# A change to a kernel

A Trainium2 kernel in raw Bass. Each change is traced through the code before it is run; then its result is given, and at the end why.

## The inputs

From the reference program:

~~~python
D_MODEL = 1024
BATCH = 1
SEQ = 512
DEPTH = 2
DEC_BATCH = 8
DEC_SEQ = 16
PAST_LEN = 512
CHUNK = 64
N_META = 16
N_MIXERS = 2
N_GLA = (DEPTH + 1) // 2
N_CONV = DEPTH // 2
GLA_HEADS = 4
GLA_DK = D_MODEL // 2 // GLA_HEADS
GLA_DV = D_MODEL // GLA_HEADS
GLA_HK = GLA_HEADS * GLA_DK
GLA_HV = GLA_HEADS * GLA_DV
GLA_GATE_RANK = 16
GLA_TAU = 16.0
GLA_IN = 2 * GLA_HK + 2 * GLA_HV + GLA_GATE_RANK
CONV_W = 3
D_FF = 2816
EPS = 1e-6
kernel_name = "hybrid_gla_shortconv_convffn_stream_step"
_drawn_inputs = setup_inputs
def setup_inputs(seed: int = 0) -> dict:
    key = jax.random.key(seed)
    ks = jax.random.split(key, 24)
    def nrm(k, shape, scale):
        return jax.random.normal(k, shape, jnp.float32) * scale
    D, F2 = D_MODEL, 2 * D_FF
    return {
        "x_prompt": nrm(ks[0], (BATCH, SEQ, D), 1.0),
        "x_sample": nrm(ks[1], (DEC_BATCH, DEC_SEQ, D), 1.0),
        "state_gla": nrm(ks[2], (N_GLA, DEC_BATCH, GLA_HEADS, GLA_DK, GLA_DV), 1.0),
        "cache_conv": nrm(ks[3], (N_CONV, DEC_BATCH, CONV_W - 1, D), 1.0),
        "cache_ffn": nrm(ks[4], (DEPTH, DEC_BATCH, CONV_W - 1, F2), 1.0),
        "meta": nrm(ks[5], (N_META, D), 1.0),
        "norm_mix": 1.0 + nrm(ks[6], (DEPTH, D), 0.05),
        "norm_ffn": 1.0 + nrm(ks[7], (DEPTH, D), 0.05),
        "norm_final": 1.0 + nrm(ks[8], (D,), 0.05),
        "gla_w_in": nrm(ks[9], (N_GLA, D, GLA_IN), D ** -0.5),
        "gla_w_gate_up": nrm(ks[10], (N_GLA, GLA_GATE_RANK, GLA_HK), GLA_GATE_RANK ** -0.5),
        "gla_b_gate": nrm(ks[11], (N_GLA, GLA_HK), 0.1),
        "gla_head_gain": 1.0 + nrm(ks[12], (N_GLA, GLA_HEADS, GLA_DV), 0.05),
        "gla_w_out": nrm(ks[13], (N_GLA, GLA_HV, D), GLA_HV ** -0.5),
        "sc_w_in": nrm(ks[14], (N_CONV, D, 3 * D), D ** -0.5),
        "sc_conv_w": nrm(ks[15], (N_CONV, CONV_W, D), CONV_W ** -0.5),
        "sc_w_out": nrm(ks[16], (N_CONV, D, D), D ** -0.5),
        "ffn_w_up": nrm(ks[17], (DEPTH, D, F2), D ** -0.5),
        "ffn_conv_w": nrm(ks[18], (DEPTH, CONV_W, F2), CONV_W ** -0.5),
        "ffn_conv_b": nrm(ks[19], (DEPTH, F2), 0.01),
        "ffn_w_down": nrm(ks[20], (DEPTH, D_FF, D), D_FF ** -0.5),
    }
def setup_inputs(seed=0):
    import zlib
    import numpy as np
    out = dict(_drawn_inputs(seed))
    spreads = {}
    factors = {'ffn_conv_b': 5.579}
    for name, (base, spread) in spreads.items():
        noise = np.random.default_rng([zlib.crc32(name.encode()), seed]).standard_normal(out[name].shape)
        drawn = base * np.exp(spread * noise) if base else spread * noise
        out[name] = __import__('jax').numpy.asarray(drawn.astype(out[name].dtype))
    for name, factor in factors.items():
        out[name] = (out[name] * factor).astype(out[name].dtype)
    return out
~~~

## The kernel

This version passes the check below. Parts that the changes do not touch are left out, as marked.

~~~python
import concourse.bass as bass
from concourse import mybir
F32 = mybir.dt.float32
F32R = mybir.dt.float32r
U8 = mybir.dt.uint8
I32 = mybir.dt.int32
ALU = mybir.AluOpType
ACT = mybir.ActivationFunctionType
AX = mybir.AxisListType
P = 128
D = 1024
KT = D // P
PROMPT = 16 + 512
SEQS, SLEN = 8, 16
SAMPLE = SEQS * SLEN
TOK = PROMPT + SAMPLE
HALF = TOK // 2
HP = PROMPT // 2
HEADS, DV = 4, 256
CH = 128
NCH = PROMPT // CH
TAIL = NCH * CH
FF = 2816
FT = FF // P
ZT = 2 * FT
PADDED = 2 + PROMPT + SEQS * (2 + SLEN)
SB = 2 + PROMPT
SW = 2 + SLEN
YN = PADDED - 2
LAST = PROMPT
ZW = LAST + (1 + SEQS) * SW
BANK = 512
RING = 4
TAU = 16.0
LEVELS = [1, 2, 4, 8, 16, 32, 64]
N_UNITS = 2 * HEADS + 16 + 8 + 2 * (ZT + FT) + 24 + 8
GROUPS = FT // 2
TRIPS = (GROUPS - 3) // 2
RING_TURNS = 3
MIX_G = 4
C_NORM, C_BGATE, C_GAIN = 0, 40, 44
C_SCW, C_FFN = 52, 76
C_CCACHE = C_FFN + 2 * ZT * 4
C_EVEN = C_CCACHE + KT * 16
C_ODD, C_EPS = C_EVEN + 1, C_EVEN + 2
N_PAR = C_EVEN + 3
class SlotPlan:
    def __init__(self):
        self.used = [0] * RING
        self.next = 0
        self.steps = {}
    def straight(self, *names):
        for name in names:
            p = self.next % RING
            self.steps[name] = (p, self.used[p], 0)
            self.used[p] += 1
            self.next += 1
    def loop(self, names, trips):
        per = [0] * RING
        where = [(self.next + j) % RING for j in range(len(names))]
        for p in where:
            per[p] += 1
        seen = [0] * RING
        for name, p in zip(names, where):
            self.steps[name] = (p, self.used[p] + seen[p], per[p])
            seen[p] += 1
        for p in range(RING):
            self.used[p] += trips * per[p]
        self.next += len(names)
    def at(self, name, i=0):
        p, base, per = self.steps[name]
        return p, (base + per * i if per else base)
# ... lines 73 to 92 left out
    for layer in range(2):
# ... lines 94 to 115 left out
def build(nc, x_in, w_in, wgd_in, wgu_in, par_in, reset_in, mask_in, s0_in, zc_in,
          y_out, sp_out, ss_out, zl_out, cl_out):
    slots = plan_slots()
    base = (nc.sbuf_base + 31) // 32 * 32
    at = [base]
    def sb(name, shape, dt=F32, offset=None, size=None):
        if offset is not None:
            return nc.alloc_sbuf_tensor_at(name, shape, dt, offset=offset)
        n = 4
        for d in shape[1:]:
            n *= d
        t = nc.alloc_sbuf_tensor_at(name, shape, dt, offset=at[0])
        at[0] += (n + 31) // 32 * 32
        return t
# ... lines 130 to 138 left out
    par = sb("par", [P, N_PAR])
    rstd = sb("rstd", [P, TOK])
# ... lines 141 to 151 left out
    AT = sb("AT", [P, HEADS, TOK])
    spare = at[0]
    osq = sb("osq", [P, 2, TOK])
    dec = sb("dec", [P, HEADS, 13])
    gla_end = at[0]
    reset = sb("reset", [P, TOK], offset=AT_at)
    gd = sb("gd", [32, TOK], offset=AT_at + T4)
# ... lines 159 to 168 left out
    mask = mask_words[:, :].bitcast(U8).rearrange("p (l t) -> p l t", l=8)
    s0 = sb("s0", [P, 2, SEQS, DV], offset=xh_at)
    snew = sb("snew", [P, 2, SEQS, DV], offset=xh_at + 16384)
    o32 = sb("o32", [P, 2, TOK], offset=xh_at + 32768)
    osum = sb("osum", [P, TOK], offset=xh_at + 32768 + 2 * T4)
    chain = sb("chain", [P, 5, DV], offset=b_at)
    kd = sb("kd", [P, 7, P], offset=b_at + 5120)
    oh = sb("oh", [P, KT, TOK], F32R, offset=sr_at)
    ol = sb("ol", [P, KT, TOK], F32R, offset=qk_at)
    at[0] = qk_at
    gh = sb("gh", [P, 4, TOK], F32R)
    gl = sb("gl", [P, 4, TOK], F32R)
    assert at[0] <= sr_at
    at[0] = sr_at
    y = sb("y", [P, 2, PADDED])
    sg = sb("sg", [P, PADDED])
    hh = sb("hh", [P, TOK])
    cg = sb("cg", [P, TOK])
    bg = sb("bg", [P, 2, TOK])
    assert at[0] <= b_at
    at[0] = b_at
    sq = sb("sq", [P, KT, TOK])
    zc = sb("zc", [P, 2 * ZT, 16])
    zl = sb("zl", [P, 2 * ZT, 18])
    cl = sb("cl", [P, KT, 18])
    zp = sb("zp", [P, 4, ZW])
    at[0] = max(at[0], gla_end)
    assert at[0] <= nc.sbuf_top
    ps = nc.alloc_psum_tensor("ps", [P, RING, 2 * BANK], F32)
    names = ["par_in", "gla_in", "wgd_done", "hi_done", "lo_done", "units_used", "consts",
             "xs_hi", "xs_lo", "sq_done", "sum_done", "std_done", "soft_done", "mask_in", "d_done", "e_done",
             "lev_done", "r_silu", "dec_done", "chain_stored", "osq_done", "osum_done", "o_done", "x_back",
             "zc_in", "pads_in", "y_done", "zl_saved", "gate_silu", "g_done", "cpads_in", "cy_done",
             "cl_saved", "out_done", "written", "tables_out"]
    sem = {n: nc.alloc_semaphore(n) for n in names}
    filled = [nc.alloc_semaphore(f"filled{i}") for i in range(RING)]
    freed = [nc.alloc_semaphore(f"freed{i}") for i in range(RING)]
    landed = [nc.alloc_semaphore(f"landed{i}") for i in range(RING)]
    x_in_s = [nc.alloc_semaphore(f"x_in{i}") for i in range(KT)]
    snew_stored = [nc.alloc_semaphore(f"snew_stored{i}") for i in range(2)]
    s0_in_s = [nc.alloc_semaphore(f"s0_in{i}") for i in range(2)]
    def two(ap):
        return ap.rearrange("p (h t) -> p h t", h=2)
    def slot(p, n=HALF):
        return ps[:, p, :].rearrange("p (h t) -> p h t", h=2)[:, :, 0:n]
    def blocks(ap, n):
        return ap.rearrange("p (n t) -> p n t", t=n)
    def norm_col(n, m):
        return par[:, C_NORM + 8 * n + m:C_NORM + 8 * n + m + 1]
    block = nc.Block()
    block.__enter__()
    @block.sync
    def _(sp):
        sp.dma_start(raw[:, 0, :, :], w_in[0]).then_inc(landed[0], 16)
        sp.dma_start(par[:, :], par_in).then_inc(sem["par_in"], 16)
        for k in range(KT):
            sp.dma_start(x[:, k, :], x_in[:, k, :]).then_inc(x_in_s[k], 16)
            if k % 2 and k // 2 + 1 < RING:
                sp.dma_start(raw[:, k // 2 + 1, :, :], w_in[k // 2 + 1]).then_inc(landed[k // 2 + 1], 16)
        with sp.Fori(0, N_UNITS // RING - 1) as i:
            for j in range(RING):
                sp.wait_ge(sem["lo_done"], RING * i + j + 1)
                sp.dma_start(raw[:, j, :, :], w_in[bass.ds(RING * i + (RING + j), 1)]
                             .rearrange("u p m n -> p (u m) n")).then_inc(landed[j], 16)
    @block.gpsimd
    def _(pool):
        pool.memset(ones[:, :], 1.0)
        pool.memset(ident[:, :], 0.0)
        pool.drain()
        pool.affine_select(out=ident[:, :], in_=ident[:, :], compare_op=ALU.not_equal, fill=1.0, base=0,
                           pattern=[[-1, P]], channel_multiplier=1).then_inc(sem["consts"], 1)
        def low(j, done):
            pool.wait_ge(sem["hi_done"], done)
            pool.tensor_tensor(wl[:, j, :, :], raw[:, j, :, :], wh[:, j, :, :].bitcast(F32),
                               ALU.subtract).then_inc(sem["lo_done"], 1)
        pool.wait_ge(sem["lo_done"], 1)
        for j in range(1, RING):
            low(j, j + 1)
        with pool.Fori(0, N_UNITS // RING - 1) as i:
            for j in range(RING):
                low(j, RING * i + (RING + j + 1))
    @block.tensor
    def _(pe):
        unit = [0]
        def open_slot(step, i=0):
            p, n = slots.at(step, i)
            if not (isinstance(n, int) and n == 0):
                pe.wait_ge(freed[p], n)
            return p
        def copied(step):
            p, n = slots.at(step)
            pe.wait_ge(freed[p], n + 1)
        def weights(n_ready):
            pe.wait_ge(sem["lo_done"], n_ready)
        def project(step, hi, lo, n_ready, ring, cut, i=0, release=1, before=None):
            p = open_slot(step, i)
            weights(n_ready)
# ... lines 266 to 276 left out
            mm.then_inc(filled[p], 1)
        def project_down(step, f0, n_ready, rings, i=0, release=1, g_count=None):
            weights(n_ready)
            pe.wait_ge(sem["g_done"], g_count)
# ... lines 281 to 290 left out
        def norm_sum(n):
            p = open_slot(("norm", n))
            pe.wait_ge(sem["sum_done"], n + 1)
            src = osq[:, 0, :] if n == 0 else hh
            for c, a in ((0, 0), (BANK, HALF)):
                mm = pe.matmul(ps[:, p, c:c + HALF], ones[:, :], src[:, a:a + HALF], start=True, stop=True)
            mm.then_inc(filled[p], 1)
        n_unit = 0
        def x_ready(n):
            return lambda k: pe.wait_ge(sem["xs_lo"], KT * n + k + 1)
        pe.wait_ge(sem["consts"], 1)
        for h in range(HEADS):
# ... lines 303 to 340 left out
        starts = [c * CH for c in range(NCH)] + [TAIL, PROMPT]
        def to_tokens(step, src, release=0):
            p = open_slot(step)
            for t, a in enumerate(starts):
                mm = pe.transpose(ps[:, p, t * P:(t + 1) * P], src[:, a:a + P], ident[:, :])
                if t == 0 and release:
                    mm.then_inc(sem["units_used"], release)
            mm.then_inc(filled[p], 1)
        def value(kind, h, e):
            nonlocal n_unit
            project((kind, h, e), xh, xl, n_unit + 1, n_unit % RING, HALF)
            n_unit += 1
        def transpose_v(h, e):
            copied(("v", h, e))
            to_tokens(("vT", h, e), stage[:, e, :])
# ... lines 356 to 370 left out
        def transpose_k(h):
            pe.wait_ge(sem["lev_done"], 9 * h + 8)
            to_tokens(("kT", h), qk[:, 2 * h, :], release=1 if h == 0 else 0)
        def update(h, j, n, lhsT, rhs):
            p, _ = slots.at(("U", h, j))
            return pe.matmul(ps[:, p, n * DV:(n + 1) * DV], lhsT, rhs, start=True, stop=True,
                             skip_group_check=True), p
# ... lines 378 to 415 left out
                def mm_o(a, z, lhsT, rhs, start, stop):
                    return pe.matmul(ps[:, p, a:z], lhsT, rhs, start=start, stop=stop, skip_group_check=True)
# ... lines 418 to 434 left out
        for m in range(KT):
            project(("w_out", m), oh, ol, n_unit + 1, n_unit % RING, HALF, release=1 if m else 0,
                    before=(lambda k: k % 2 or pe.wait_ge(sem["o_done"], k // 2 + 1)) if m == 0 else None)
            n_unit += 1
        g_before = 0
        for layer in range(2):
            if layer == 1:
# ... lines 442 to 456 left out
                g_before += 2 * MIX_G
            def z_units(g, i=0, release=1, norm=None):
                nonlocal n_unit
                for j in range(4):
                    u = n_unit + j
                    project(("z", layer, g, j), xh, xl, 12 * i + (u + 1), u % RING, HP, i=i,
                            release=release if j == 0 else 1,
                            before=x_ready(norm) if norm is not None and j == 0 else None)
                    if norm is not None and j == 1:
                        norm_sum(norm)
                n_unit += 4
            def down_units(g, count, i=0, release=1):
                nonlocal n_unit
                u = n_unit
                project_down(lambda m: ("down", layer, g, m), 2 * (g % 2), 12 * i + (u + 2),
                             [u % RING, (u + 1) % RING], i=i, release=release, g_count=count)
                n_unit += 2
            z_units(0, release=2 if layer else 1, norm=1 + 2 * layer)
            z_units(1)
            with nc.Fori(0, TRIPS, engines=[mybir.EngineType.PE], hint_back_edge=True) as i:
                for g in range(2):
                    down_units(g, 4 * i + (g_before + 2 * g + 2), i=i)
                    z_units(2 + g, i=i, release=2)
            n_unit += 12 * (TRIPS - 1)
            down_units(8, g_before + 18)
            z_units(10, release=2)
            down_units(9, g_before + 20)
            down_units(10, g_before + 22, release=2)
            g_before += FT
        norm_sum(4)
        assert n_unit == N_UNITS
    @block.vector
    def _(dve):
        def take(step, i=0):
            p, n = slots.at(step, i)
            dve.wait_ge(filled[p], n + 1)
            return p
        def split_low(n, m):
            dve.wait_ge(sem["xs_hi"], KT * min(n, 3) + m + 1)
            dve.scalar_tensor_tensor(out=xl[:, m, :], in0=x[:, m, :], scalar=norm_col(n, m),
                                     in1=xh[:, m, :].bitcast(F32), op0=ALU.mult,
                                     op1=ALU.subtract).then_inc(sem["xs_lo"], 1)
        def sum_squares(n):
            dve.wait_ge(sem["sq_done"], KT * (n + 1))
            src, out = (sq0, osq[:, 0, :]) if n == 0 else (sq, hh[:, :])
            dve.tensor_reduce(out, src[:, :, :].rearrange("p k t -> p t k"), AX.X,
                              ALU.add).then_inc(sem["sum_done"], 1)
        def invert_std(n):
            dve.wait_ge(sem["std_done"], n + 1)
            dve.reciprocal(rstd[:, :], rstd[:, :])
            dve.drain()
        def update_x(steps, n):
            for m in range(KT):
                p = take(steps(m))
                dve.tensor_tensor(two(x[:, m, :]), slot(p), two(x[:, m, :]), ALU.add).then_inc(freed[p], 1)
                if m and n < 4:
                    split_low(n, m - 1)
            if n < 4:
                split_low(n, KT - 1)
            sum_squares(n)
        dve.wait_ge(sem["hi_done"], 1)
        dve.tensor_tensor(wl[:, 0, :, :], raw[:, 0, :, :], wh[:, 0, :, :].bitcast(F32),
                          ALU.subtract).then_inc(sem["lo_done"], 1)
        dve.wait_ge(sem["par_in"], 16)
        for m in range(KT):
            split_low(0, m)
        sum_squares(0)
        dve.wait_ge(sem["gla_in"], 48)
        dve.tensor_copy(wgd[:, :, 0:16], wgd_raw[:, :, :])
        dve.drain()
        dve.tensor_tensor(wgd[:, :, 16:32], wgd_raw[:, :, :], wgd[:, :, 0:16].bitcast(F32),
                          ALU.subtract).then_inc(sem["wgd_done"], 1)
        invert_std(0)
        def take_kq(h):
            p = take(("k", h))
            dve.tensor_tensor(two(qk[:, 2 * h, :]), slot(p), two(rstd[:, :]), ALU.mult).then_inc(freed[p], 1)
            p = take(("q", h))
            dve.scalar_tensor_tensor(out=two(qk[:, 2 * h + 1, :]), in0=slot(p), scalar=float(P) ** -0.5,
                                     in1=two(rstd[:, :]), op0=ALU.mult, op1=ALU.mult).then_inc(freed[p], 1)
        take_kq(0)
        p = take("gate_down")
        dve.tensor_tensor(two(gd[:, :]), slot(p)[0:32], two(rstd[0:32, :]), ALU.mult).then_inc(freed[p], 1)
        for h in range(HEADS):
            p = take(("gate_up", h))
            dve.tensor_scalar(two(pre[:, h, :]), slot(p), par[:, C_BGATE + h:C_BGATE + h + 1], None,
                              ALU.add).then_inc(freed[p], 1)
        take_kq(1)
        dve.wait_ge(sem["soft_done"], 1)
        dve.scalar_tensor_tensor(out=pre[:, :, :], in0=pre[:, :, :], scalar=0.0, in1=soft[:, :, :],
                                 op0=ALU.min, op1=ALU.subtract)
        dve.drain()
        for h in range(HEADS):
            dve.tensor_tensor_scan(b[:, h, :], reset[:, :], pre[:, h, :], 0.0, ALU.mult, ALU.add)
        dve.drain()
        take_kq(2)
        take_kq(3)
        def width(t):
            return TOK if LEVELS[t] < SLEN else TAIL
        def distance(h, t):
            if t < 7:
# ... lines 557 to 559 left out
                dve.tensor_tensor(blocks(dE[:, t % 2, 0:w], 2 * m), bb, ref,
                                  ALU.subtract).then_inc(sem["d_done"], 1)
                return
            for a, z, m in ((0, TAIL, CH), (TAIL, TOK, SLEN)):
                bb = blocks(b[:, h, a:z], m)
                ref = bb[:, :, m - 1:m].to_broadcast([P, (z - a) // m, m])
                last = dve.tensor_tensor(blocks(dE[:, t % 2, a:z], m), ref, bb, ALU.subtract)
            last.then_inc(sem["d_done"], 1)
        def decayed(h, t):
            dve.wait_ge(sem["e_done"], 9 * h + t + 1)
            k, q = qk[:, 2 * h, :], qk[:, 2 * h + 1, :]
            if t < 7:
                m, w = LEVELS[t], width(t)
                for src, part in ((k, slice(0, m)), (q, slice(m, 2 * m))):
                    last = dve.tensor_tensor(blocks(lev[:, t % 2, 0:w], 2 * m)[:, :, part],
                                             blocks(dE[:, t % 2, 0:w], 2 * m)[:, :, part],
                                             blocks(src[:, 0:w], 2 * m)[:, :, part], ALU.mult)
            else:
                src = k if t == 7 else q
                last = dve.tensor_tensor(src, src, dE[:, t % 2, :], ALU.mult)
            last.then_inc(sem["lev_done"], 1)
        def keep(h, lv):
            p = take(("A", h, lv))
            w = TOK if lv == 0 else width(lv - 1)
            dve.copy_predicated(AT[:, h, 0:w], mask[:, lv, 0:w], ps[:, p, 0:w]).then_inc(freed[p], 1)
        def take_value(kind, h, e):
            if kind == "v" and h:
                dve.wait_ge(sem["r_silu"], 2 * (h - 1) + e + 1)
            if kind == "r":
                take(("vT", h, e))
            p = take((kind, h, e))
            dve.tensor_tensor(two(stage[:, e, :]), slot(p), two(rstd[:, :]), ALU.mult).then_inc(freed[p], 1)
        for h in range(HEADS):
            dve.memset(AT[:, h, :], 0.0)
            distance(h, 0)
            distance(h, 1)
            decayed(h, 0)
            if h == 0:
                dve.wait_ge(sem["mask_in"], 16)
            for n, (kind, e) in enumerate((("v", 0), ("v", 1), ("r", 0), ("r", 1))):
                take_value(kind, h, e)
                dve.drain()
                keep(h, 2 * n)
                if n < 3:
                    distance(h, 2 * n + 2)
                decayed(h, 2 * n + 1)
                dve.drain()
                keep(h, 2 * n + 1)
                if n < 3:
                    distance(h, 2 * n + 3)
                decayed(h, 2 * n + 2)
            dve.drain()
        def finish(h):
            p, n = slots.at(("head_norm", h))
            dve.wait_ge(freed[p], n + 1)
            dve.reciprocal(osq[:, 0, :], osq[:, 0, :])
            dve.drain()
            dve.tensor_tensor(o32[:, :, :], o32[:, :, :],
                              osq[:, 0:1, :].to_broadcast([P, 2, TOK]), ALU.mult)
            dve.drain()
            dve.tensor_copy(oh[:, 2 * h:2 * h + 2, :], o32[:, :, :])
            dve.drain()
            dve.tensor_tensor(ol[:, 2 * h:2 * h + 2, :], o32[:, :, :],
                              oh[:, 2 * h:2 * h + 2, :].bitcast(F32), ALU.subtract).then_inc(sem["o_done"], 1)
        for h in range(HEADS):
            dve.wait_ge(sem["dec_done"], h + 1)
            if h:
                dve.wait_ge(sem["chain_stored"], 16 * h)
            p = take(("U", h, 0))
            dve.tensor_copy(chain[:, 0, :], ps[:, p, 0:DV])
            dve.drain()
            for c in range(1, NCH):
                ins = dve.scalar_tensor_tensor(out=chain[:, c, :], in0=chain[:, c - 1, :],
                                               scalar=dec[:, h, c:c + 1], in1=ps[:, p, c * DV:(c + 1) * DV],
                                               op0=ALU.mult, op1=ALU.add)
                if c == NCH - 1:
                    ins.then_inc(freed[p], 1)
                dve.drain()
            dve.wait_ge(s0_in_s[h % 2], 16 * (h // 2 + 1))
            if h >= 2:
                dve.wait_ge(snew_stored[h % 2], 16)
            for s in range(SEQS):
                n = s % 4
                if n == 0:
                    p = take(("U", h, 1 + s // 4))
                ins = dve.scalar_tensor_tensor(out=snew[:, h % 2, s, :], in0=s0[:, h % 2, s, :],
                                               scalar=dec[:, h, 5 + s:6 + s], in1=ps[:, p, n * DV:(n + 1) * DV],
                                               op0=ALU.mult, op1=ALU.add)
                if n == 3:
                    ins.then_inc(freed[p], 1)
            p = take(("U", h, 3))
            dve.scalar_tensor_tensor(out=chain[:, 4, :], in0=chain[:, 3, :], scalar=dec[:, h, 4:5],
                                     in1=ps[:, p, 0:DV], op0=ALU.mult, op1=ALU.add).then_inc(freed[p], 1)
            if h:
                finish(h - 1)
            for e in range(2):
                p = take(("o", h, e))
                dve.wait_ge(sem["osq_done"], 2 * h + e + 1)
                if e == 0:
                    dve.drain()
                dve.scalar_tensor_tensor(out=o32[:, e, :], in0=ps[:, p, 0:TOK],
                                         scalar=par[:, C_GAIN + 2 * h + e:C_GAIN + 2 * h + e + 1],
                                         in1=sr[:, 2 * h + e, :], op0=ALU.mult,
                                         op1=ALU.mult).then_inc(freed[p], 1)
            dve.tensor_tensor(osum[:, :], osq[:, 0, :], osq[:, 1, :], ALU.add).then_inc(sem["osum_done"], 1)
        dve.memset(zp[:, :, 0:2], 0.0)
        finish(HEADS - 1)
        dve.wait_ge(sem["x_back"], 16)
        update_x(lambda m: ("w_out", m), 1)
        def convolve(src, out, w_col, bias):
            dve.tensor_scalar(out, src[:, 0:YN], w_col(0), w_col(3) if bias else None, ALU.mult,
                              ALU.add if bias else ALU.bypass)
            for j in (1, 2):
                dve.drain()
                last = dve.scalar_tensor_tensor(out=out, in0=src[:, j:j + YN], scalar=w_col(j), in1=out,
                                                op0=ALU.mult, op1=ALU.add)
            return last
        def gate_hidden(gate, f):
            up = y[:, 1, :]
            dve.tensor_tensor(hh[:, 0:PROMPT], gate[0][:, 0:PROMPT], up[:, 0:PROMPT], ALU.mult)
            dve.tensor_tensor(blocks(hh[:, PROMPT:TOK], SLEN), gate[1],
                              blocks(up[:, SB:PADDED], SW)[:, :, 0:SLEN], ALU.mult)
            dve.drain()
            dve.tensor_copy(gh[:, f, :], hh[:, :])
            dve.drain()
            dve.tensor_tensor(gl[:, f, :], hh[:, :], gh[:, f, :].bitcast(F32),
                              ALU.subtract).then_inc(sem["g_done"], 1)
        def take_padded(p, zi, factor, cut):
            if cut == HP:
                dve.tensor_tensor(zp[:, zi, 2:SB].rearrange("p (h t) -> p h t", h=2), slot(p, HP),
                                  factor[:, 0:PROMPT].rearrange("p (h t) -> p h t", h=2), ALU.mult)
            else:
                dve.tensor_tensor(zp[:, zi, 2:2 + cut], ps[:, p, 0:cut], factor[:, 0:cut], ALU.mult)
                dve.tensor_tensor(zp[:, zi, 2 + cut:SB], ps[:, p, BANK:BANK + PROMPT - cut],
                                  factor[:, cut:PROMPT], ALU.mult)
            a = BANK + PROMPT - cut
            dve.tensor_tensor(blocks(zp[:, zi, SB:PADDED], SW)[:, :, 2:SW], blocks(ps[:, p, a:a + SAMPLE], SLEN),
                              blocks(factor[:, PROMPT:TOK], SLEN), ALU.mult).then_inc(freed[p], 1)
        def z_unit(step, layer, z, j, i=0):
            zz = z + layer * ZT
            p = take(step, i)
            if not (isinstance(z, int) and zz < 4):
                dve.wait_ge(sem["zl_saved"], zz - 3)
            take_padded(p, j, rstd, HP)
            dve.drain()
            dve.wait_ge(sem["pads_in"], zz + 1)
            def col(c):
                return par[:, bass.ds(zz * 4 + (C_FFN + c), 1)]
            convolve(zp[:, j, :], y[:, j % 2, 0:YN], col, True).then_inc(sem["y_done"], 1)
        def group(layer, g, z0, i=0, f_count=None):
            for j in range(4):
                z_unit(("z", layer, g, j), layer, z0 + j, j, i)
                if j % 2:
                    dve.drain()
                    dve.wait_ge(sem["gate_silu"], f_count + (j + 1) // 2)
                    gate_hidden((sg[:, :], blocks(sg[:, SB:PADDED], SW)[:, :, 0:SLEN]), 2 * (g % 2) + j // 2)
        def down(layer, g, i=0):
            for m in range(KT):
                p = take(("down", layer, g, m), i)
                dve.tensor_tensor(two(x[:, m, :]), slot(p), two(x[:, m, :]), ALU.add).then_inc(freed[p], 1)
            dve.drain()
        def mixer():
            dve.wait_ge(sem["zl_saved"], ZT)
            for g in range(MIX_G + 1):
                if g < MIX_G:
                    for e in range(2):
                        E = 2 * g + e
                        dve.drain()
                        p = take(("mix", g, 3 * e))
                        dve.tensor_tensor(two(bg[:, e, :]), slot(p), two(rstd[:, :]),
                                          ALU.mult).then_inc(freed[p], 1)
                        p = take(("mix", g, 3 * e + 1))
                        dve.tensor_tensor(two(cg[:, :]), slot(p), two(rstd[:, :]), ALU.mult).then_inc(freed[p], 1)
                        dve.drain()
                        dve.tensor_tensor(cg[:, :], cg[:, :], rstd[:, :], ALU.mult)
                        dve.drain()
                        p = take(("mix", g, 3 * e + 2))
                        if E >= 2:
                            dve.wait_ge(sem["cl_saved"], E - 1)
                        take_padded(p, e, cg, HALF)
                        dve.drain()
                        dve.wait_ge(sem["cpads_in"], E + 1)
                        convolve(zp[:, e, :], y[:, 1, 0:YN],
                                 lambda c: par[:, C_SCW + 3 * E + c:C_SCW + 3 * E + c + 1],
                                 False).then_inc(sem["cy_done"], 1)
                        dve.drain()
                        gate_hidden((bg[:, e, :], blocks(bg[:, e, PROMPT:TOK], SLEN)), E % 4)
                if 1 <= g < MIX_G:
                    for m in range(KT):
                        p = take(("mix_out", g - 1, m))
                        dve.tensor_tensor(two(x[:, m, :]), slot(p), two(x[:, m, :]), ALU.add).then_inc(freed[p], 1)
                    dve.drain()
            update_x(lambda m: ("mix_out", MIX_G - 1, m), 3)
        for layer in range(2):
            n = 1 + 2 * layer
            if layer == 1:
                mixer()
                dve.wait_ge(sem["cl_saved"], KT)
            f0 = layer * FT
            invert_std(n)
            group(layer, 0, 0, f_count=f0)
            group(layer, 1, 4, f_count=f0 + 2)
            with dve.Fori(0, TRIPS) as i:
                for g in range(2):
                    down(layer, g, i)
                    group(layer, 2 + g, 8 * i + (8 + 4 * g), i, 4 * i + (f0 + 4 + 2 * g))
            down(layer, 8)
            group(layer, 10, 40, f_count=f0 + 20)
            down(layer, 9)
            update_x(lambda m: ("down", layer, 10, m), n + 1)
            if layer == 0:
                invert_std(2)
        invert_std(4)
        for m in range(KT):
            dve.scalar_tensor_tensor(out=x[:, m, :], in0=x[:, m, :], scalar=norm_col(4, m), in1=rstd[:, :],
                                     op0=ALU.mult, op1=ALU.mult).then_inc(sem["out_done"], 1)
    @block.scalar
    def _(act):
        eps = par[:, C_EPS:C_EPS + 1]
        def take(step, i=0):
            p, n = slots.at(step, i)
            act.wait_ge(filled[p], n + 1)
            return p
        def copied(step):
            p, n = slots.at(step)
            act.wait_ge(freed[p], n + 1)
        def split_high(n, m):
            act.activation(xh[:, m, :], x[:, m, :], ACT.Copy, scale=norm_col(n, m)).then_inc(sem["xs_hi"], 1)
        def square(n, m):
            act.activation((sq0 if n == 0 else sq)[:, m, :], x[:, m, :], ACT.Square).then_inc(sem["sq_done"], 1)
        def root(n):
            p, _ = slots.at(("norm", n))
            take(("norm", n))
            act.activation(two(rstd[:, :]), slot(p), ACT.Sqrt, bias=eps, scale=1.0 / D)
            act.drain()
            act.nop().then_inc(sem["std_done"], 1)
            act.nop().then_inc(freed[p], 1)
        def norm_inputs(steps, n, u=None):
            for m in range(KT):
                copied(steps(m))
                if n < 4:
                    split_high(n, m)
                square(n, m)
                if u is not None:
                    high(u + m)
        def high(u, i=0):
            if isinstance(u, int) and u >= N_UNITS:
                return
            j = u % RING
            act.wait_ge(landed[j], 16 * RING_TURNS * i + 16 * (u // RING + 1))
            if u >= RING:
                act.wait_ge(sem["units_used"], RING * RING_TURNS * i + (u - RING + 1))
            act.activation(wh[:, j, :, :], raw[:, j, :, :], ACT.Copy).then_inc(sem["hi_done"], 1)
        high(0)
        act.dma_start(wgd_raw[:, :, :], wgd_in).then_inc(sem["gla_in"], 16)
        act.dma_start(wgu[:, :], wgu_in).then_inc(sem["gla_in"], 16)
        act.dma_start(reset[:, :], reset_in).then_inc(sem["gla_in"], 16)
        act.wait_ge(sem["par_in"], 16)
        for m in range(KT):
            act.wait_ge(x_in_s[m], 16)
            split_high(0, m)
            if m < 6 and m % 2:
                high(m // 2 + 1)
        for m in range(KT):
            square(0, m)
        act.drain()
        act.wait_ge(sem["xs_lo"], KT)
        act.dma_start(mask_words[:, :], mask_in).then_inc(sem["mask_in"], 16)
        root(0)
        high(4)
        high(5)
        for h in range(HEADS):
            copied(("gate_up", h))
            act.activation(soft[:, h, :], pre[:, h, :], ACT.Abs)
        act.drain()
        act.activation(soft[:, :, :], soft[:, :, :], ACT.Exp, scale=-1.0)
        act.drain()
        act.activation(soft[:, :, :], soft[:, :, :], ACT.Ln, bias=1.0).then_inc(sem["soft_done"], 1)
        for u in range(6, 2 * HEADS + RING):
            high(u)
        def decay(h, t):
            w = TOK if t >= 7 or LEVELS[t] < SLEN else TAIL
            e = dE[:, t % 2, 0:w]
            if t < 8:
                act.wait_ge(sem["d_done"], 8 * h + t + 1)
            if t < 7:
                act.activation(e, e, ACT.Abs)
                act.drain()
                act.activation(e, e, ACT.Exp, scale=-1.0 / TAU).then_inc(sem["e_done"], 1)
            elif t == 7:
                act.activation(e, e, ACT.Exp, scale=1.0 / TAU).then_inc(sem["e_done"], 1)
            else:
                act.wait_ge(sem["lev_done"], 9 * h + 7)
                act.activation(e, b[:, h, :], ACT.Exp, scale=1.0 / TAU).then_inc(sem["e_done"], 1)
        def v_to_tokens(h, e):
            p = take(("vT", h, e))
            c = (2 * h + e) * P
            act.copy(v_tok[:, :, c:c + P], blocks(ps[:, p, 0:6 * P], P)).then_inc(freed[p], 1)
        def gate_r(h, e):
            copied(("r", h, e))
            act.activation(sr[:, 2 * h + e, :], stage[:, e, :], ACT.Silu).then_inc(sem["r_silu"], 1)
        for h in range(HEADS):
# ... lines 862 to 869 left out
            decay(h, 4)
            decay(h, 5)
            v_to_tokens(h, 1)
            gate_r(h, 0)
            high(u + 2)
            decay(h, 6)
            decay(h, 7)
            gate_r(h, 1)
            if h + 1 < HEADS:
                high(u + 3)
            decay(h, 8)
            act.activation(dec[:, h, 0:4], blocks(b[:, h, 0:TAIL], CH)[:, :, CH - 1], ACT.Exp, scale=1.0 / TAU)
            act.activation(dec[:, h, 4:13], blocks(b[:, h, TAIL:TOK], SLEN)[:, :, SLEN - 1], ACT.Exp,
                           scale=1.0 / TAU).then_inc(sem["dec_done"], 1)
        def load_states(h):
            act.dma_start(s0[:, h % 2, :, :], s0_in[:, h, :, :]).then_inc(s0_in_s[h % 2], 16)
        def k_to_tokens(h):
            p = take(("kT", h))
            act.copy(kd[:, 0:5, :], blocks(ps[:, p, 0:5 * P], P))
            for odd in range(2):
                last = act.activation(kd[:, 5 + odd, :], ps[:, p, 5 * P:6 * P], ACT.Copy,
                                      scale=par[:, C_EVEN + odd:C_EVEN + odd + 1])
            last.then_inc(freed[p], 1)
        def head_root(h):
            p = take(("head_norm", h))
            act.activation(two(osq[:, 0, :]), slot(p), ACT.Sqrt, bias=eps, scale=1.0 / DV).then_inc(freed[p], 1)
        take(("r", HEADS - 1, 1))
        load_states(0)
        load_states(1)
        act.wait_ge(sem["lev_done"], 9 * HEADS)
        copied(("A", HEADS - 1, 7))
        act.drain()
        act.dma_start(x[:, :, :], x_in).then_inc(sem["x_back"], 16)
        high(2 * HEADS + 16 + RING - 1)
        k_to_tokens(0)
        for h in range(HEADS):
            if h:
                head_root(h - 1)
            if h + 1 < HEADS:
                k_to_tokens(h + 1)
            copied(("U", h, 3))
            act.dma_start(sp_out[:, h, :], chain[:, 4, :]).then_inc(sem["chain_stored"], 16)
            act.dma_start(ss_out[:, h, :, :], snew[:, h % 2, :, :]).then_inc(snew_stored[h % 2], 16)
            for e in range(2):
                p = take(("o", h, e))
                if e == 0 and h:
                    act.wait_ge(sem["o_done"], h)
                act.activation(osq[:, e, :], ps[:, p, 0:TOK], ACT.Square).then_inc(sem["osq_done"], 1)
            if h + 2 < HEADS:
                load_states(h + 2)
# ... lines 920 to 925 left out
        unit = 2 * HEADS + 16 + RING
        norm_inputs(lambda m: ("w_out", m), 1, unit)
        unit += KT
        def pads(z, j, layer):
            zz = z + layer * ZT
            act.copy(blocks(zp[:, j, SB:PADDED], SW)[:, :, 0:2],
                     zc[:, bass.ds(zz, 1), :].rearrange("p z (s w) -> p (z s) w", w=2)
                     ).then_inc(sem["pads_in"], 1)
        def z_unit(z, j, layer, more=True):
            zz = z + layer * ZT
            act.wait_ge(sem["y_done"], zz + 1)
            act.copy(zl[:, bass.ds(zz, 1), :].rearrange("p z (s w) -> p (z s) w", w=2),
                     blocks(zp[:, j, LAST:ZW], SW)[:, :, 0:2]).then_inc(sem["zl_saved"], 1)
        def gate(f_count):
            act.wait_ge(sem["g_done"], f_count[1])
            act.activation(sg[:, 0:YN], y[:, 0, 0:YN], ACT.Silu).then_inc(sem["gate_silu"], 1)
        act.wait_ge(sem["zc_in"], 16)
        g_before = 0
        for layer in range(2):
            if layer == 1:
# ... lines 946 to 956 left out
                for g in range(MIX_G):
                    for e in range(2):
                        E = 2 * g + e
# ... lines 960 to 963 left out
                        act.copy(cl[:, E, :].rearrange("p (s w) -> p s w", w=2),
                                 blocks(zp[:, E % 2, LAST:ZW], SW)[:, :, 0:2]).then_inc(sem["cl_saved"], 1)
                        if E + 2 < KT:
                            c = C_CCACHE + 16 * (E + 2)
# ... lines 968 to 983 left out
            for j in range(4):
                pads(j, j, layer)
            def z_group(z0, f, more, i=0):
                nonlocal unit
                for j in range(4):
                    z_unit(z0 + j, j, layer)
                    if j % 2 == 0:
                        gate((None, f + j // 2))
                    if more:
                        pads(z0 + j + 4, j, layer)
                    high(unit, i)
                    unit += 1
            def down_units(i=0):
                nonlocal unit
                high(unit, i)
                high(unit + 1, i)
                unit += 2
# ... lines 1001 to 1027 left out
    def _(sp):
        for m in range(KT):
            sp.wait_ge(sem["out_done"], m + 1)
            sp.dma_start(y_out[:, m, :], x[:, m, :]).then_inc(sem["written"], 16)
        sp.wait_ge(sem["written"], 16 * KT)
    block.__exit__(None, None, None)
def _units(w, cols):
    return [w[:, c:c + P].reshape(KT, P, P).transpose(1, 0, 2) for c in cols]
def _down_units(w, f):
    return [w[P * t:P * (t + 1), :].reshape(P, KT, P) for t in f]
def _weights(gla_w_in, gla_w_out, sc_w_in, sc_w_out, up, down):
    import numpy as np
    units = []
# ... lines 1041 to 1045 left out
    def ffn(layer):
        def z(g):
            return _units(up[layer], [P * f + FF * half for f in (2 * g, 2 * g + 1) for half in range(2)])
        def d(g):
            return _down_units(down[layer], (2 * g, 2 * g + 1))
        out = z(0) + z(1)
        for g in range(2, GROUPS):
            out += d(g - 2) + z(g)
        return out + d(GROUPS - 2) + d(GROUPS - 1)
    def mix_z(g):
        return _units(sc_w_in, [P * e + D * part for e in (2 * g, 2 * g + 1) for part in range(3)])
# ... lines 1057 to 1062 left out
def _tiles(a):
    return a.T.reshape(-1, P, a.shape[0]).transpose(1, 0, 2)
def _masks():
    import numpy as np
    out = np.zeros((P, 8, TOK), np.uint8)
    for start, n in [(c * CH, CH) for c in range(NCH)] + [(TAIL, 16), (PROMPT, SAMPLE)]:
        s, t = np.arange(n)[:, None], np.arange(n)[None, :]
        out[:n, 0, start:start + n] = s == t
        for lv, m in enumerate(LEVELS):
            if m < SLEN or n == CH and start < TAIL:
                out[:n, lv + 1, start:start + n] = (s // (2 * m) == t // (2 * m)) & (s % (2 * m) < m) & (t % (2 * m) >= m)
    return out.reshape(P, -1).view(np.int32)
def kernel(**inputs):
# ... lines 1076 to 1081 left out
    par = np.zeros((P, N_PAR), np.float32)
# ... lines 1083 to 1110 left out
    for name, v in ins.items():
        arrays[name] = np.ascontiguousarray(v)
        args.append(nc.dram_tensor(name, v.shape, mb.dt.from_np(v.dtype), kind="ExternalInput").ap())
    for name, shape in outs.items():
        args.append(nc.dram_tensor(name, shape, mb.dt.float32, kind="ExternalOutput").ap())
# ... lines 1116 to 1127 left out
~~~

## The check

Each version is built for the chip and then run in the instruction-level simulator with its race detector on. The run must end, and the outputs must be finite and agree with the reference within bounds. A version can fail by a data race, a semaphore race, a deadlock, NaN or inf, wrong values, a read of memory that it has not written, or a refusal by the build. The simulator fills memory that was never written with NaN and refuses most reads of bytes that still belong to an earlier tile. The race detector takes semaphore waits and drains, with what follows from them, as order. Queue order serves between TensorE's matmuls and transposes, except in the row-tile case below; on another engine it does not order a compute instruction's write after an earlier compute instruction's read, whatever the distance. It also counts as data races, when nothing orders them, two engines on one PSUM bank and 32-partition quadrant, reads included; two matmuls from different row tiles of one tiling mode into one bank and quadrant; and two Pool instructions in which different Q7 cores both read or both write the same 16 partitions, the cores being counted from each operand's start partition. A wait on an engine's compute instruction covers its earlier compute instructions. Most reads of SBUF or PSUM bytes last written under another tensor's name are refused, padding included.

## Change 1, to the kernel above

~~~diff
--- before.py
+++ after.py
@@ -196,7 +196,7 @@
     assert at[0] <= nc.sbuf_top
     ps = nc.alloc_psum_tensor("ps", [P, RING, 2 * BANK], F32)
     names = ["par_in", "gla_in", "wgd_done", "hi_done", "lo_done", "units_used", "consts",
-             "xs_hi", "xs_lo", "sq_done", "sum_done", "std_done", "soft_done", "mask_in", "d_done", "e_done",
+             "xs_hi", "xs_lo", "sq_done", "sum_done", "std_done", "head_std_done", "soft_done", "mask_in", "d_done", "e_done",
              "lev_done", "r_silu", "dec_done", "chain_stored", "osq_done", "osum_done", "o_done", "x_back",
              "zc_in", "pads_in", "y_done", "zl_saved", "gate_silu", "g_done", "cpads_in", "cy_done",
              "cl_saved", "out_done", "written", "tables_out"]
@@ -501,10 +501,19 @@
             src, out = (sq0, osq[:, 0, :]) if n == 0 else (sq, hh[:, :])
             dve.tensor_reduce(out, src[:, :, :].rearrange("p k t -> p t k"), AX.X,
                               ALU.add).then_inc(sem["sum_done"], 1)
+        def inverse_root(step, rooted, count, r, v, d):
+            p = take(step)
+            dve.tensor_scalar(two(v), slot(p), 1.0 / d, par[:, C_EPS:C_EPS + 1], ALU.mult,
+                              ALU.add).then_inc(freed[p], 1)
+            dve.wait_ge(rooted, count)
+            dve.scalar_tensor_tensor(out=v, in0=v, scalar=-0.5, in1=r, op0=ALU.mult, op1=ALU.mult)
+            dve.drain()
+            dve.tensor_tensor(v, v, r, ALU.mult)
+            dve.drain()
+            dve.scalar_tensor_tensor(out=r, in0=v, scalar=1.5, in1=r, op0=ALU.add, op1=ALU.mult)
+            dve.drain()
         def invert_std(n):
-            dve.wait_ge(sem["std_done"], n + 1)
-            dve.reciprocal(rstd[:, :], rstd[:, :])
-            dve.drain()
+            inverse_root(("norm", n), sem["std_done"], n + 1, rstd[:, :], osq[:, 1, :] if n == 0 else cg[:, :], D)
         def update_x(steps, n):
             for m in range(KT):
                 p = take(steps(m))
@@ -610,10 +619,7 @@
                 decayed(h, 2 * n + 2)
             dve.drain()
         def finish(h):
-            p, n = slots.at(("head_norm", h))
-            dve.wait_ge(freed[p], n + 1)
-            dve.reciprocal(osq[:, 0, :], osq[:, 0, :])
-            dve.drain()
+            inverse_root(("head_norm", h), sem["head_std_done"], h + 1, osq[:, 0, :], osq[:, 1, :], DV)
             dve.tensor_tensor(o32[:, :, :], o32[:, :, :],
                               osq[:, 0:1, :].to_broadcast([P, 2, TOK]), ALU.mult)
             dve.drain()
@@ -706,18 +712,25 @@
             def col(c):
                 return par[:, bass.ds(zz * 4 + (C_FFN + c), 1)]
             convolve(zp[:, j, :], y[:, j % 2, 0:YN], col, True).then_inc(sem["y_done"], 1)
-        def group(layer, g, z0, i=0, f_count=None):
+        def group(layer, g, z0, i=0, f_count=None, late=True):
             for j in range(4):
                 z_unit(("z", layer, g, j), layer, z0 + j, j, i)
-                if j % 2:
-                    dve.drain()
-                    dve.wait_ge(sem["gate_silu"], f_count + (j + 1) // 2)
-                    gate_hidden((sg[:, :], blocks(sg[:, SB:PADDED], SW)[:, :, 0:SLEN]), 2 * (g % 2) + j // 2)
-        def down(layer, g, i=0):
+                if j == 1 or j == 3 and not late:
+                    gate_z(g, j, f_count)
+        def gate_z(g, j, f_count):
+            dve.drain()
+            dve.wait_ge(sem["gate_silu"], f_count + (j + 1) // 2)
+            gate_hidden((sg[:, :], blocks(sg[:, SB:PADDED], SW)[:, :, 0:SLEN]), 2 * (g % 2) + j // 2)
+        def down(layer, g, i=0, late=None):
             for m in range(KT):
+                if m == 2 and late:
+                    late()
                 p = take(("down", layer, g, m), i)
                 dve.tensor_tensor(two(x[:, m, :]), slot(p), two(x[:, m, :]), ALU.add).then_inc(freed[p], 1)
             dve.drain()
+        def gate_mix(E):
+            dve.drain()
+            gate_hidden((bg[:, E % 2, :], blocks(bg[:, E % 2, PROMPT:TOK], SLEN)), E % 4)
         def mixer():
             dve.wait_ge(sem["zl_saved"], ZT)
             for g in range(MIX_G + 1):
@@ -742,10 +755,12 @@
                         convolve(zp[:, e, :], y[:, 1, 0:YN],
                                  lambda c: par[:, C_SCW + 3 * E + c:C_SCW + 3 * E + c + 1],
                                  False).then_inc(sem["cy_done"], 1)
-                        dve.drain()
-                        gate_hidden((bg[:, e, :], blocks(bg[:, e, PROMPT:TOK], SLEN)), E % 4)
+                        if e == 0 or g == 0:
+                            gate_mix(E)
                 if 1 <= g < MIX_G:
                     for m in range(KT):
+                        if m == 2:
+                            gate_mix(2 * g + 1)
                         p = take(("mix_out", g - 1, m))
                         dve.tensor_tensor(two(x[:, m, :]), slot(p), two(x[:, m, :]), ALU.add).then_inc(freed[p], 1)
                     dve.drain()
@@ -757,15 +772,16 @@
                 dve.wait_ge(sem["cl_saved"], KT)
             f0 = layer * FT
             invert_std(n)
-            group(layer, 0, 0, f_count=f0)
+            group(layer, 0, 0, f_count=f0, late=False)
             group(layer, 1, 4, f_count=f0 + 2)
             with dve.Fori(0, TRIPS) as i:
                 for g in range(2):
-                    down(layer, g, i)
-                    group(layer, 2 + g, 8 * i + (8 + 4 * g), i, 4 * i + (f0 + 4 + 2 * g))
-            down(layer, 8)
+                    count = 4 * i + (f0 + 2 + 2 * g)
+                    down(layer, g, i, lambda: gate_z(1 + g, 3, count))
+                    group(layer, 2 + g, 8 * i + (8 + 4 * g), i, count + 2)
+            down(layer, 8, late=lambda: gate_z(9, 3, f0 + 18))
             group(layer, 10, 40, f_count=f0 + 20)
-            down(layer, 9)
+            down(layer, 9, late=lambda: gate_z(10, 3, f0 + 20))
             update_x(lambda m: ("down", layer, 10, m), n + 1)
             if layer == 0:
                 invert_std(2)
@@ -775,7 +791,6 @@
                                      op0=ALU.mult, op1=ALU.mult).then_inc(sem["out_done"], 1)
     @block.scalar
     def _(act):
-        eps = par[:, C_EPS:C_EPS + 1]
         def take(step, i=0):
             p, n = slots.at(step, i)
             act.wait_ge(filled[p], n + 1)
@@ -788,12 +803,10 @@
         def square(n, m):
             act.activation((sq0 if n == 0 else sq)[:, m, :], x[:, m, :], ACT.Square).then_inc(sem["sq_done"], 1)
         def root(n):
-            p, _ = slots.at(("norm", n))
-            take(("norm", n))
-            act.activation(two(rstd[:, :]), slot(p), ACT.Sqrt, bias=eps, scale=1.0 / D)
+            copied(("norm", n))
+            act.activation(rstd[:, :], osq[:, 1, :] if n == 0 else cg[:, :], ACT.Ln)
             act.drain()
-            act.nop().then_inc(sem["std_done"], 1)
-            act.nop().then_inc(freed[p], 1)
+            act.activation(rstd[:, :], rstd[:, :], ACT.Exp, scale=-0.5).then_inc(sem["std_done"], 1)
         def norm_inputs(steps, n, u=None):
             for m in range(KT):
                 copied(steps(m))
@@ -891,8 +904,10 @@
                                       scale=par[:, C_EVEN + odd:C_EVEN + odd + 1])
             last.then_inc(freed[p], 1)
         def head_root(h):
-            p = take(("head_norm", h))
-            act.activation(two(osq[:, 0, :]), slot(p), ACT.Sqrt, bias=eps, scale=1.0 / DV).then_inc(freed[p], 1)
+            copied(("head_norm", h))
+            act.activation(osq[:, 0, :], osq[:, 1, :], ACT.Ln)
+            act.drain()
+            act.activation(osq[:, 0, :], osq[:, 0, :], ACT.Exp, scale=-0.5).then_inc(sem["head_std_done"], 1)
         take(("r", HEADS - 1, 1))
         load_states(0)
         load_states(1)
~~~

### Trace

1. Hunks in order.
   - A semaphore `head_std_done` is added.
   - `inverse_root` is added. `invert_std(n)` calls it with rstd and `osq[:, 1, :]` (n = 0) or `cg` (n > 0).
   - `finish(h)` calls it with `osq[:, 0, :]` and `osq[:, 1, :]`, taking slot `("head_norm", h)`.
   - `group`, `gate_z` and `down` move the j = 3 gate of FFN groups 1 to 10 into the next `down`, at m == 2.
   - `gate_mix` moves the mixer's e = 1 gate for g ≥ 1 into `mix_out` g-1, at m == 2.
   - The layer loop passes the new lambdas.
   - The ScalarE `root` and `head_root` now wait for `freed`, compute Ln then Exp(-0.5·), and increment `std_done` or `head_std_done`. `eps` goes.

2. Arithmetic: v = sum/d + eps, r = exp(-0.5 ln v). Then v becomes -0.5·v·r, then times r, and r becomes (v + 1.5)·r. That is r(1.5 - 0.5·v·r²), one Newton step towards v^-½, which is what sqrt followed by reciprocal gave. The order of operands in `op0=ALU.add, op1=ALU.mult` is right.

3. Operand legality: `tensor_scalar` reads one PSUM tensor, with an fp32 immediate and a [P, 1] fp32 pointer, and writes SBUF. The Trainium skill limits VectorE to one tensor input from PSUM and does not count pointer scalars. The other operations have two SBUF inputs from partition 0. Closed.

4. Is v ordered between the two engines? The write of v carries `.then_inc(freed[p], 1)`; ScalarE's `copied` waits n + 1; Ln reads v; a drain stands before Exp, which reads what Ln wrote; Exp increments `std_done`; VectorE waits n + 1 before touching v or r. The wait on Exp covers Ln. Dependent VectorE operations have `dve.drain()` between them, and one follows the last. The `freed` increment also covers VectorE's earlier reads of rstd before Ln overwrites it.

5. For n = 0, who else holds `osq[:, 1, :]`? Its allocation starts at `spare`, and lines 159 to 168 may place another tensor there. `osq[:, 0, :]` is already live at this point as the sum, but the printed lines do not fix the second half's neighbours. `wgd` is written just before and is still to be read by TensorE, so an overlap would matter. This remains open as a layout risk; no printed offset shows one.

6. For n = 1, `cg` overlaps `oh`. In bytes from sr_at: y takes 5408, sg ends at 8128, hh at 10752, cg at 13376; `oh` spans 20992. `update_x` has taken all eight `w_out` fills by then, so TensorE's reads of `oh` are finished. `sum_squares(1)` already writes `hh` in the same span. For n = 2, 3 and 4, cg's VectorE readers in the mixer lie behind drains. The first read of cg follows its own write under that name.

7. Head buffers: `osum` reads both halves of osq and increments `osum_done`; the head-norm fill depends on it, so the later write of `osq[:, 1, :]` is ordered. ScalarE's Ln overwrites half 0 only after `freed`. The next head's Square at e = 0 waits `o_done` ≥ h, which follows `finish(h-1)` and covers the Newton reads.

8. Does the new ScalarE wait close a cycle? In trip h = 1, `head_root(0)` blocks until VectorE reaches `finish(0)`, after U(1,0) to U(1,3). VectorE needs `chain_stored` ≥ 16, issued in ScalarE trip 0; s0 of head 1, loaded before the loop; and kd of head 1, made by `k_to_tokens(1)` in trip 0. For h = 2, state 2 was requested at the end of trip 0 and `snew_stored[0]` comes from trip 0. For h = 3, both come from trip 1. None needs ScalarE's current trip.

9. PSUM slots in the same place: the head-norm slot used to be freed by ScalarE and is now freed by VectorE after U(h,3). Were head_norm(h-1) to stand directly before U(h,0) in the plan, U(h,3) would be the fourth slot after it, the same ring entry, and would wait for ever. Were it issued after U(h,3), no cycle arises. `plan_slots` is left out, as is the TensorE order there. kT(h+1) must come after U(h), because its wait is the only thing guarding kd against U(h)'s reads. VectorE's `finish(h-1)` after U(h,3) suggests the same place for head_norm, but it is not printed. Open, the weightiest unknown.

10. Norm slots in the layers: TensorE issues z0, z1, norm, z2, then z3 over z0's entry. VectorE takes norm first, before z0, and three slots cover that. The ScalarE wait for VectorE needs nothing later: `cl_saved` ≥ KT precedes invert_std(3), and its saves belong to the mixer.

11. FFN counts: TRIPS = 4. Trip 0, g = 0: count = f0 + 2, `gate_z(1, 3)` waits f0 + 4, ScalarE's fourth silu. Trip 2, g = 1: count = f0 + 12, for group 6, waits f0 + 14. Trip 3, g = 1: count = f0 + 16, group 8. Then `down(8)` uses f0 + 18 for group 9 and `down(9)` f0 + 20 for group 10. The parities 1 + g agree with the real groups 1 + g + 2i. The lambda runs inside the call, so late binding does no harm.

12. TensorE's needs: down(0) waits 2 gates, both of group 0 (`late=False`). down(1) waits 4; group 1's last is made in down(0). Down 8 waits g_before + 18; group 8's is made in down 7. Down 9 waits 20 and down 10 waits 22, made in downs 8 and 9. No gate sits inside the down that requires it.

13. ScalarE at that moment: the silu for j = 2 is issued before its j = 3 work and before `down_units`. `high(44)` waits units_used 41, a down(0) unit, but the late gate no longer needs ScalarE by then. At the next group's j = 0, `gate` waits only for earlier gates; these were made by the end of the preceding down.

14. Overwrites: gh entry 2·(g%2)+1 is rewritten while the down reads the other pair; its previous reader's fills were all taken. `y[:, 1]` and sg stay untouched until the next group. `gate_z` opens with a drain, protecting hh, and `down` ends with one, protecting hh before `sum_squares`.

15. Mixer: g = 0 gates both at once. E = 3, 5, 7 are gated in mix_out 0, 1, 2, before mix_out 1, 2, 3 use them. Entry 1 for E = 5 was last read by mix_out 0. The TensorE waits of the mixer are left out; the two gates of group g-1 exist before mix_out g-1 in any case. bg[:, 1] and y[:, 1] survive until the next group, and `gate_mix` drains first.

16. Weighing: arithmetic, handshake, counts and buffer lives hold. What remains is the unseen place of head_norm in the slot ring (a hang) and the unseen neighbours of `osq[:, 1, :]`. The riskiest new access is the VectorE write of v into `osq[:, 1, :]` in `finish`, closed by `take(step)` after `osum_done`. The forecast is a pass, with a deadlock as the chief alternative.

Verdict before the run: it passes the check (chance of passing: 66 in 100).

### Result

The version passed the check.

## Why change 1 passed

A near version failed with a data race:

~~~text
PsumBankConflict: PSUM bank conflict (core 0): Activation READ(ps) and the earlier DVE READ(ps) both use PSUM bank 4, partitions 0-31, and nothing orders them: the earlier instruction is DVE instruction #13 and engine Activation is only synchronized with DVE instructions through #10.
[cut]
~~~

From that version to this one:

~~~diff
--- before.py
+++ after.py
@@ -504,9 +504,8 @@
         def inverse_root(step, rooted, count, r, v, d):
             p = take(step)
-            dve.tensor_scalar(two(v), slot(p), 1.0 / d, par[:, C_EPS:C_EPS + 1], ALU.mult, ALU.add)
+            dve.tensor_scalar(two(v), slot(p), 1.0 / d, par[:, C_EPS:C_EPS + 1], ALU.mult,
+                              ALU.add).then_inc(freed[p], 1)
             dve.wait_ge(rooted, count)
-            dve.drain()
-            dve.scalar_tensor_tensor(out=v, in0=v, scalar=-0.5, in1=r, op0=ALU.mult,
-                                     op1=ALU.mult).then_inc(freed[p], 1)
+            dve.scalar_tensor_tensor(out=v, in0=v, scalar=-0.5, in1=r, op0=ALU.mult, op1=ALU.mult)
             dve.drain()
             dve.tensor_tensor(v, v, r, ALU.mult)
@@ -793,5 +792,4 @@
     @block.scalar
     def _(act):
-        eps = par[:, C_EPS:C_EPS + 1]
         def take(step, i=0):
             p, n = slots.at(step, i)
@@ -806,6 +804,6 @@
             act.activation((sq0 if n == 0 else sq)[:, m, :], x[:, m, :], ACT.Square).then_inc(sem["sq_done"], 1)
         def root(n):
-            p = take(("norm", n))
-            act.activation(two(rstd[:, :]), slot(p), ACT.Ln, bias=eps, scale=1.0 / D)
+            copied(("norm", n))
+            act.activation(rstd[:, :], osq[:, 1, :] if n == 0 else cg[:, :], ACT.Ln)
             act.drain()
             act.activation(rstd[:, :], rstd[:, :], ACT.Exp, scale=-0.5).then_inc(sem["std_done"], 1)
@@ -907,6 +905,6 @@
             last.then_inc(freed[p], 1)
         def head_root(h):
-            p = take(("head_norm", h))
-            act.activation(two(osq[:, 0, :]), slot(p), ACT.Ln, bias=eps, scale=1.0 / DV)
+            copied(("head_norm", h))
+            act.activation(osq[:, 0, :], osq[:, 1, :], ACT.Ln)
             act.drain()
             act.activation(osq[:, 0, :], osq[:, 0, :], ACT.Exp, scale=-0.5).then_inc(sem["head_std_done"], 1)
~~~

The place most easily broken is the norm slot in PSUM, which two engines now have an interest in. In the passing version only VectorE reads it: `dve.tensor_scalar(two(v), slot(p), 1.0 / d, ...)` copies it to SBUF and carries `.then_inc(freed[p], 1)`. ScalarE waits `copied(("norm", n))` and then runs Ln on `osq[:, 1, :]` or `cg`, so it never opens the bank. That same increment orders the write of v before Ln.

In the near version both engines waited only for `filled[p]`: ScalarE ran `act.activation(two(rstd[:, :]), slot(p), ACT.Ln, ...)` while VectorE's `tensor_scalar`, with no increment, read the same slot. The message says exactly this: an Activation READ(ps) and a DVE READ(ps) on bank 4, partitions 0-31, unordered. Bank 4 is the first bank of ring entry 2; the instruction's step is likely norm 0. `head_root` had the same pattern (not reported in the part of the message shown).

The rule is in the message, and the Trainium skill's PSUM page agrees: two engines on one bank and quadrant collide, reads included, with wrong data and status 1004. The kernel before the change had ScalarE alone read these slots.

On a chip. No chip run of this version is shown, and a pass in the simulator leaves that open.

The trace in hindsight. The forecast was right. Step 4 decided it: the `freed` increment and `copied` order v between the engines. It did not say that this also keeps ScalarE off the PSUM bank, which is what the near version broke; step 9 notes only that VectorE now frees the slot. Two sentences go too far, without changing the forecast. Step 9 calls the wait for kT(h+1) the only guard on kd; that holds at h = 0 only, since for h ≥ 1 `head_root(h - 1)` runs before `k_to_tokens(h + 1)` and its `copied` already follows VectorE's take of U(h,3). Step 4 says drains separate the dependent VectorE operations, but none stands between `tensor_scalar` and the first `scalar_tensor_tensor`; `dve.wait_ge(rooted, count)` orders that pair. Steps 5 and 9 rested on left-out lines (the neighbours of `osq[:, 1, :]`, the place of head_norm in `plan_slots`), as did step 15 on the mixer's TensorE waits; step 7 relied on unprinted lines for the head-norm sum waiting on `osum_done`. The pass settles all four for the simulator.

To carry over. When a reduction's tail is split between ScalarE and VectorE, check that the two do not both read its PSUM slot on the same `filled` wait: unordered reads of one bank and quadrant already conflict, so one engine should be ordered behind the other's increment or read an SBUF copy.
